# A change to a kernel

A Trainium2 kernel in Tile. Each change is traced through the code before it is run; then its result is given, and at the end why.

## The inputs

From the reference program:

~~~python
D_MODEL = 1024
BATCH = 1
SEQ = 256
DEPTH = 2
N_MIXERS = 2
N_HEADS = 8
HEAD_DIM = D_MODEL // N_HEADS
DIFF_HALF = HEAD_DIM // 2
MOBA_BLOCK = 256
MOBA_TOPK = 3
Q_BLOCK = 128
D_FF = -(-8 * D_MODEL // (3 * 256)) * 256
N_BUCKETS = 32
MAX_EXACT = N_BUCKETS // 2
MAX_DISTANCE = 2048
N_MOBA_LAYERS = (DEPTH + 1) // 2
N_DIFF_LAYERS = DEPTH // 2
RMS_EPS = 1e-6
NEG_INF = -1e30
DEPTH_2 = 1
N_MIXERS_2 = 3
CONF_CONV_WIDTH = 31
POOL_WINDOWS = (2, 4, 8, 16)
POOL_GROUPS = len(POOL_WINDOWS)
POOL_GROUP_DIM = D_MODEL // POOL_GROUPS
SHORT_CONV_WIDTH = 3
FFN_CONV_WIDTH = 3
D_FF_2 = 2816
LN_EPS = 1e-5
N_A = (DEPTH_2 + N_MIXERS_2 - 1) // N_MIXERS_2
N_B = (DEPTH_2 + N_MIXERS_2 - 2) // N_MIXERS_2
N_C = (DEPTH_2 + N_MIXERS_2 - 3) // N_MIXERS_2
_drawn_inputs = setup_inputs
def setup_inputs(seed=0):
    out = dict(first_inputs(seed))
    for name, value in second_inputs(seed + 1).items():
        if name != "x":
            out[name + "_2"] = value
    return out
def setup_inputs(seed=0):
    import zlib
    import numpy as np
    out = dict(_drawn_inputs(seed))
    spreads = {}
    factors = {'mod_b_2': 2.814,
     'norm_pre_mix_2': 5.671,
     'norm_post_mix_2': 6.04,
     'norm_pre_ffn_2': 4.676,
     'norm_post_ffn_2': 6.213,
     'a_pw1_b_2': 8.0,
     'a_dw_b_2': 7.641,
     'a_ln_g_2': 5.156,
     'a_ln_b_2': 8.0,
     'a_pw2_b_2': 8.0,
     'f_dw_b_2': 8.0}
    for name, (base, spread) in spreads.items():
        noise = np.random.default_rng([zlib.crc32(name.encode()), seed]).standard_normal(out[name].shape)
        drawn = base * np.exp(spread * noise) if base else spread * noise
        out[name] = __import__('jax').numpy.asarray(drawn.astype(out[name].dtype))
    for name, factor in factors.items():
        out[name] = (out[name] * factor).astype(out[name].dtype)
    return out
~~~

## The kernel

This version passes the check below.

~~~python
import math
from contextlib import ExitStack
import numpy as np
import concourse.bass as bass
import concourse.tile as tile
from concourse import mybir
from concourse.masks import make_identity
from concourse._compat import with_exitstack
F32 = mybir.dt.float32
F32R = mybir.dt.float32r
AF = mybir.ActivationFunctionType
ALU = mybir.AluOpType
PSUM = bass.MemoryType.PSUM
DRAM = bass.MemoryType.DRAM
P = 128
S = 256
D = 1024
NH = 8
DH = 128
FF = 2816
NK = D // P
EPS = 1e-6
LN_EPS = 1e-5
CW = 31
N_BUCKETS = 32
MAX_DISTANCE = 2048
BIG = 1e30
DVE_TILES = 2
PE_TILES = tuple(range(DVE_TILES, D // P))
UW = S + CW
def bucket_rows():
    exact = N_BUCKETS // 2
    rel = np.maximum(255 - np.arange(384), 0)
    nf = np.maximum(rel, 1).astype(np.float32)
    large = exact + (np.log(nf / np.float32(exact)) / np.float32(math.log(MAX_DISTANCE / exact))
                     * np.float32(N_BUCKETS - exact)).astype(np.int32)
    large = np.minimum(large, N_BUCKETS - 1)
    b = np.where(rel < exact, rel, large)
    return (b[None, :] == np.arange(N_BUCKETS)[:, None]).astype(np.float32)
@with_exitstack
def net(ctx: ExitStack, tc: tile.TileContext, a, out):
    nc = tc.nc
    def pool(name, bufs, **kw):
        return ctx.enter_context(tc.tile_pool(name=name, bufs=bufs, **kw))
    one = pool("one", 1)
    rawp = pool("rawp", 4)
    hlp = pool("hlp", 8)
    coef = pool("coef", 3)
    two = pool("two", 2)
    work = pool("work", 10)
    small = pool("small", 4)
    big = pool("big", 1)
    acc = pool("acc", 4, space=PSUM)
    up = pool("up", 2, space=PSUM)
    tr = pool("tr", 2, space=PSUM)
    dram = pool("dram", 1, space=DRAM)
    newest = {}
    spare = ["v", "oh", "ol"]
    def load(parts):
        if spare:
            raw = big.tile([P, 2048], F32, name="raw0", tag=spare.pop())
        else:
            raw = rawp.tile([P, 2048], F32, name="raw")
        for dst, src in parts(raw):
            nc.sync.dma_start(dst, src)
        return raw
    def parked(*tags):
        rooms = []
        for tag in tags:
            if tag == "q":
                for _ in range(2):
                    t = two.tile([P, 1024], F32R, name="park", tag=tag)
                    rooms.append(t)
            else:
                t = big.tile([P, 2, 1024], F32R, name="park", tag=tag)
                rooms += [t[:, 0, :], t[:, 1, :]]
        return rooms
    def split(raw, blocks=False, rooms=None):
        pieces = []
        for j in range(2):
            r = raw[:, 1024 * j:1024 * j + 1024]
            if rooms:
                h, l = rooms[2 * j], rooms[2 * j + 1]
            else:
                h = hlp.tile([P, 1024], F32R, name="h")
                l = hlp.tile([P, 1024], F32R, name="l")
            if blocks:
                r = raw.rearrange("p (k n) -> p k n", k=8)[:, :, j * P:j * P + P]
                h, l = (t.rearrange("p (k n) -> p k n", k=8) for t in (h, l))
            newest["high"] = nc.scalar.activation(h, r, AF.Copy).ins
            for k in (slice(0, 4), slice(4, 8)) if blocks else (slice(0, 512), slice(512, 1024)):
                newest["split"] = nc.vector.tensor_sub(l[:, k], r[:, k], h[:, k].bitcast(F32)).ins
            pieces.append((h, l))
        return pieces
    def rows_unit(w, k0, c0, rooms=None):
        return split(load(lambda raw: [(
            raw.rearrange("p (k n) -> p k n", k=2),
            w[k0 * P:k0 * P + 256, c0:c0 + 1024].rearrange("(k p) n -> p k n", p=P))]), rooms=rooms)
    def cols_unit(w, c):
        return split(load(lambda raw: [(raw.rearrange("p (k n) -> p k n", k=8),
                                        w[:, c:c + 256].rearrange("(k p) n -> p k n", p=P))]), blocks=True)
    def half_unit(w, q, cols, rooms=None):
        def parts(raw):
            v = raw.rearrange("p (k n) -> p k n", k=4)
            return [(v[:, :, i * 256:i * 256 + 256],
                     w[512 * q:512 * q + 512, c:c + 256].rearrange("(k p) n -> p k n", p=P))
                    for i, c in enumerate(cols)]
        return [tuple(t.rearrange("p (k n) -> p k n", k=2) for t in hl) for hl in split(load(parts), rooms=rooms)]
    def mm3(ps, lh, ll, rh, rl, start, stop):
        nc.tensor.matmul(ps, lh, rh, start=start, stop=False, skip_group_check=True)
        nc.tensor.matmul(ps, lh, rl, start=False, stop=False, skip_group_check=True)
        nc.tensor.matmul(ps, ll, rh, start=False, stop=stop, skip_group_check=True)
    ident = one.tile([P, P], F32, name="ident")
    make_identity(nc, ident)
    ones32 = one.tile([P, 32], F32, name="ones32")
    nc.vector.memset(ones32, 1.0)
    mhalf = one.tile([P, 1], F32, name="mhalf")
    nc.gpsimd.memset(mhalf, -0.5)
    x = one.tile([P, 2, D], F32, name="x")
    def silu_vec(src, name, queue):
        c = one.tile([P, 8], F32, name=name + "_v")
        queue.dma_start(c, src.rearrange("(p k) -> p k", p=P))
        cs = one.tile([P, 8], F32, name=name + "_s")
        nc.scalar.activation(cs, c, AF.Silu)
        return cs
    c1 = silu_vec(a["c"][0], "c1", nc.sync)
    c2 = silu_vec(a["c_2"][0], "c2", nc.gpsimd)
    def halves(t):
        return [t[:, 0:512], t[:, 512:1024]]
    def bcast(vec):
        return bass.AP(tensor=vec.tensor, offset=vec.offset, ap=[[0, P], [1, D]])
    def bcast_coef(vec):
        t = coef.tile([P, D], F32, name="coef")
        nc.sync.dma_start(t, bcast(vec))
        return t
    scratch = dram.tile([18, D], F32, name="scratch")
    bquad = one.tile([P, 256], F32, name="bquad")
    gquad = one.tile([P, 256], F32, name="gquad")
    for t in (bquad, gquad):
        nc.gpsimd.memset(t, 0.0)
    def load_quad(vec, t, queue=nc.sync):
        queue.dma_start(t.rearrange("(g r) n -> g r n", r=32)[:, 0, :], vec.rearrange("(g n) -> g n", g=4))
        return t
    def mod_load(w, j, r, halved=False):
        src = w[:, j * D:j * D + D].rearrange("(p k) n -> p k n", k=8)[:, 2 * r:2 * r + 2, :]
        if halved:
            return load(lambda raw: [(raw[:, 1024 * kk:1024 * kk + 1024], src[:, kk, :]) for kk in range(2)])
        return load(lambda raw: [(raw.rearrange("p (k n) -> p k n", k=2), src)])
    def mod_sum(w, j, c):
        t = None
        for r in range(4):
            raw = mod_load(w, j, r)
            for kk in range(2):
                k = 2 * r + kk
                src = raw[:, 1024 * kk:1024 * kk + 1024]
                if k == 0:
                    t = one.tile([P, D], F32, name="gemv")
                with tc.issue_after(newest["split"]):
                    if k == 0:
                        nc.vector.tensor_scalar(t, src, c[:, 0:1], None, op0=ALU.mult)
                    else:
                        nc.vector.scalar_tensor_tensor(t, src, c[:, k:k + 1], t, op0=ALU.mult, op1=ALU.add)
            yield t if r == 3 else None
    def mod_finish(row, j, g, slot):
        if g is not None:
            gq = load_quad(g, gquad)
            if j % 3 == 1:
                nc.vector.scalar_tensor_tensor(row, row, 1.0, gq, op0=ALU.add, op1=ALU.mult)
            else:
                nc.vector.tensor_mul(row, row, gq)
        nc.sync.dma_start(scratch[slot].rearrange("(g n) -> g n", g=4),
                          row.rearrange("(g r) n -> g r n", r=32)[:, 0, :])
    def quads(ps, c, k, src, start, stop):
        for q in range(4):
            nc.tensor.matmul(ps[32 * q:32 * q + 32, 0:256], c[:, k:k + 1].to_broadcast([P, 32]),
                             src[:, 256 * q:256 * q + 256], start=start, stop=stop,
                             tile_position=(0, 32 * q), skip_group_check=True)
    def mod_vector(w, b, j, g, slot, c):
        bq = load_quad(b[j * D:j * D + D], bquad)
        for t in mod_sum(w, j, c):
            if t is None:
                yield
        ps = tr.tile([P, 512], F32, name="tr")
        for q in range(4):
            nc.tensor.matmul(ps[32 * q:32 * q + 32, 0:256], ones32, t[:, 256 * q:256 * q + 256],
                             start=True, stop=True, tile_position=(0, 32 * q), skip_group_check=True)
        row = work.tile([P, 256], F32, name="row", tag="w")
        nc.vector.tensor_add(row, ps[:, 0:256], bq)
        mod_finish(row, j, g, slot)
        done.add(slot)
        yield
    jobs = []
    for layer in range(3):
        if layer < 2:
            w, b, c = a["ada_w"][layer], a["ada_b"][layer], c1
            gains = [a["norm_g"][layer, i] for i in range(4)]
        else:
            w, b, c = a["mod_w_2"][0], a["mod_b_2"][0], c2
            gains = [a[n][0] for n in ("norm_pre_mix_2", "norm_post_mix_2", "norm_pre_ffn_2", "norm_post_ffn_2")]
        g_of = {0: None, 1: gains[0], 2: gains[1], 3: None, 4: gains[2], 5: gains[3]}
        for j in (1, 0, 2, 4, 3, 5):
            jobs.append((w, b, j, g_of[j], layer * 6 + j, c))
    done = set()
    def background():
        for job in jobs[2:]:
            w, b, j, g, slot, c = job
            yield from mod_vector(w, b, j, g, slot, c)
    bg = background()
    plan = {"left": 0, "slots": 0, "skip": 0}
    def bg_plan(steps, slots, skip=0):
        plan.update(left=steps, slots=slots, skip=skip)
    def bg_step():
        if plan["skip"]:
            plan["skip"] -= 1
            return
        if plan["slots"] <= 0:
            return
        n = -(-plan["left"] // plan["slots"])
        plan["slots"] -= 1
        plan["left"] -= n
        for _ in range(n):
            next(bg, None)
    def fetch(layer, j):
        slot = layer * 6 + j
        while slot not in done:
            next(bg)
        return bcast_coef(scratch[slot])
    def first_norm(T):
        bias = [bquad, gquad]
        gain = work.tile([P, 256], F32, name="gain", tag="w")
        nc.gpsimd.memset(gain, 0.0)
        for i, t in enumerate(bias):
            load_quad(jobs[i][1][jobs[i][2] * D:jobs[i][2] * D + D], t, nc.scalar)
        load_quad(jobs[0][3], gain, nc.scalar)
        sums = [acc.tile([P, 512], F32, name="acc") for _ in range(2)]
        cols = []
        for i in range(2):
            w, b, j, g, slot, c = jobs[i]
            for r in range(4):
                raw = mod_load(w, j, r, r == 3)
                if i == 0 and r == 2:
                    for h in range(2):
                        nc.sync.dma_start(x[:, h, :], a["x"][0, h * P:h * P + P, :])
                for kk in range(2):
                    k = 2 * r + kk
                    quads(sums[i], c, k, raw[:, 1024 * kk:1024 * kk + 1024], k == 0, k == 7)
            row = work.tile([P, 256], F32, name="row", tag="w")
            nc.vector.tensor_add(row, sums[i][:, 0:256], bias[i])
            if i == 0:
                nc.vector.scalar_tensor_tensor(row, row, 1.0, gain, op0=ALU.add, op1=ALU.mult)
            ps = up.tile([P, 512], F32, name="up")
            for m in range(2):
                nc.tensor.transpose(ps[:, m * P:m * P + P], row[:, m * P:m * P + P], ident)
            col = small.tile([P, 4, 2], F32, name="col")
            nc.vector.tensor_copy(col, ps[:, 0:256].rearrange("p (m q r) -> p q m r", m=2, q=4)[:, :, :, 0])
            cols.append(col.rearrange("p q m -> p (q m)"))
            if i == 0:
                for h in range(2):
                    ss = small.tile([P, 2], F32, name="ss")
                    src = halves(x[:, h, :])
                    for n in range(2):
                        squares(ss, n, src[n])
                    r = rstd_of(ss)
                    for n in range(2):
                        t = two.tile([P, 512], F32, name="hn")
                        nc.vector.tensor_scalar(t, src[n], r, None, op0=ALU.mult)
                        ps = tr.tile([P, 512], F32, name="tr")
                        for q in range(4):
                            nc.tensor.transpose(ps[:, q * P:q * P + P], t[:, q * P:q * P + P], ident)
                        nc.scalar.activation(nb[:, 4 * n:4 * n + 4, h * P:h * P + P],
                                             ps.rearrange("p (k n) -> p k n", k=4), AF.Copy)
        for k in range(NK):
            v = nb[:, k, :]
            nc.vector.tensor_scalar(v, v, cols[0][:, k:k + 1], None, op0=ALU.mult)
        def shifted(u):
            for k in (2 * u, 2 * u + 1):
                v = nb[:, k, :]
                with ExitStack() as order:
                    if u:
                        order.enter_context(tc.issue_after(newest["high"]))
                    nc.scalar.activation(T[0][:, k, :], v, AF.Identity, bias=cols[1][:, k:k + 1])
                nc.vector.scalar_tensor_tensor(T[1][:, k, :], v, cols[1][:, k:k + 1], T[0][:, k, :].bitcast(F32),
                                               op0=ALU.add, op1=ALU.subtract)
        return shifted
    nb = big.tile([P, NH, S], F32, name="nb")
    def bias_tiles():
        st = hlp.tile([P, 1024], F32, name="stage", tag="h")
        hot, tab, u, flip = st[0:N_BUCKETS, 0:384], st[0:N_BUCKETS, 384:392], st[0:NH, 400:784], st[:, 800:928]
        nc.gpsimd.dma_start(tab, a["rel_bias"])
        nc.gpsimd.dma_start(hot, a["hot"])
        nc.gpsimd.dma_start(flip, a["flip"])
        ps = tr.tile([P, 512], F32, name="tr")
        nc.tensor.matmul(ps[:NH, 0:384], tab, hot, start=True, stop=True)
        nc.vector.tensor_scalar(u, ps[:NH, 0:384], -1.0, None, op0=ALU.mult)
        nc.vector.memset(u[:, 256:384], BIG)
        d = dram.tile([NH, 384], F32, name="biasrows")
        nc.gpsimd.dma_start(d, u)
        tps = []
        for i in range(2):
            tp = hlp.tile([P, 1024], F32, name="toep", tag="l")
            nc.gpsimd.dma_start(tp.rearrange("p (h n) -> p h n", h=4),
                                bass.AP(tensor=d.tensor, offset=d.offset + 4 * 384 * i,
                                        ap=[[1, P], [384, 4], [1, S]]))
            tps.append(tp)
        yield
        for i, tp in enumerate(tps):
            for j in range(2):
                ps = tr.tile([P, 512], F32, name="tr")
                nc.tensor.matmul(ps, flip, tp[:, 512 * j:512 * j + 512], start=True, stop=True)
                nc.scalar.activation(nb[:, 4 * i + 2 * j:4 * i + 2 * j + 2, :].rearrange("p h n -> p (h n)"), ps,
                                     AF.Copy)
        yield
    lam_init = 0.8 - 0.6 * math.exp(-0.3 * 1)
    nlam = one.tile([P, 1], F32, name="nlam")
    def lam_col():
        v = a["diff_lambda"][0]
        t = work.tile([P, 4, 64], F32, name="lamv", tag="w")
        nc.gpsimd.dma_start(t, bass.AP(tensor=v.tensor, offset=v.offset, ap=[[0, P], [64, 4], [1, 64]]))
        e = small.tile([P, 2], F32, name="lame")
        j = work.tile([P, 64], F32, name="lamj", tag="w")
        for i in range(2):
            nc.vector.scalar_tensor_tensor(j, t[:, 2 * i, :], 1.0, t[:, 2 * i + 1, :], op0=ALU.mult, op1=ALU.mult,
                                           accum_out=e[:, i:i + 1])
        ex = small.tile([P, 2], F32, name="lamx")
        nc.scalar.activation(ex, e, AF.Exp)
        df = small.tile([P, 1], F32, name="lamd")
        nc.vector.tensor_sub(df, ex[:, 1:2], ex[:, 0:1])
        nc.vector.tensor_scalar(nlam, df, -lam_init, None, op0=ALU.add)
    vcol = one.tile([P, 41], F32, name="vcol")
    fcol = one.tile([P, 4, 44], F32, name="fcol")
    dcol = one.tile([P, DVE_TILES, CW], F32, name="dcol")
    def columns():
        r1 = two.tile([41, P], F32, name="rowsa", tag="kk")
        at = 0
        for v, n in ((a["a_pw1_b_2"][0], 16), (a["a_dw_b_2"][0], 8), (a["a_ln_g_2"][0], 8),
                     (a["a_ln_b_2"][0], 8), (a["diff_subln_g"][0], 1)):
            nc.sync.dma_start(r1[at:at + n, :], v.rearrange("(k p) -> k p", p=P))
            at += n
        ps = tr.tile([P, 512], F32, name="tr")
        nc.tensor.transpose(ps[:, :41], r1, ident[:41, :41])
        nc.vector.tensor_copy(vcol, ps[:, :41])
        nc.vector.tensor_scalar(vcol[:, 40:41], vcol[:, 40:41], 1.0 - lam_init, None, op0=ALU.mult)
        for i in range(4):
            rf = two.tile([44, P], F32, name="rowsf", tag="kk")
            v = a["f_dw_b_2"][0] if i == 3 else a["f_dw_w_2"][0, i]
            nc.sync.dma_start(rf, v.rearrange("(k p) -> k p", p=P))
            ps = tr.tile([P, 512], F32, name="tr")
            nc.tensor.transpose(ps[:, :44], rf, ident[:44, :44])
            nc.vector.tensor_copy(fcol[:, i, :], ps[:, :44])
        rd = two.tile([CW, DVE_TILES * P], F32, name="rowsd", tag="kk")
        nc.sync.dma_start(rd, a["a_dw_w_2"][0, :, 0:DVE_TILES * P])
        ps = tr.tile([P, 512], F32, name="tr")
        for t in range(DVE_TILES):
            nc.tensor.transpose(ps[:, t * CW:t * CW + CW], rd[:, t * P:t * P + P], ident[:CW, :CW])
        nc.vector.tensor_copy(dcol.rearrange("p t k -> p (t k)"), ps[:, :DVE_TILES * CW])
    sel = one.tile([P, 32], F32, name="sel")
    taps = one.tile([P, 8, 32], F32, name="taps")
    conv_lhs = {}
    def conv_taps():
        w = a["a_dw_w_2"][0]
        for j in range(4):
            rows = slice(32 * j, 32 * j + 32)
            nc.vector.tensor_copy(sel[rows, :], ident[rows, rows])
        for i in range(2):
            r = work.tile([P, 4, 32], F32, name="tapr", tag="w")
            if i == 1:
                nc.vector.memset(r[96:128, 3, :], 0.0)
            for q in range(4):
                m = 4 * i + q
                n = min(4, CW - 4 * m)
                nc.sync.dma_start(r[32 * q:32 * q + 32, 0:n, :],
                                  bass.AP(tensor=w.tensor, offset=w.offset + 4 * m * D, ap=[[32, 32], [D, n], [1, 32]]))
            ps = tr.tile([P, 512], F32, name="tr")
            nc.tensor.transpose(ps[:, 0:P], r.rearrange("p j c -> p (j c)"), ident)
            nc.vector.tensor_copy(taps[:, 4 * i:4 * i + 4, :].rearrange("p m t -> p (m t)"), ps[:, 0:P])
    def conv_weights(ts):
        for t in ts:
            i = PE_TILES.index(t)
            if i < 4:
                if i % 2 == 0:
                    base = big.tile([P, 2, 8, 4, 32], F32, name="dwl", tag=("oh", "ol")[i // 2])
                d = base[:, i % 2]
            elif i == 4:
                d = one.tile([P, 8, 4, 32], F32, name="dwl4", tag="gemv")
            else:
                d = coef.tile([P, 8, 4, 32], F32, name="dwl5", tag="coef")
            for m in range(8):
                nc.vector.tensor_tensor(d[:, m], taps[:, m, 4 * t:4 * t + 4].unsqueeze(2).to_broadcast([P, 4, 32]),
                                        sel[:, None, :].to_broadcast([P, 4, 32]), op=ALU.mult)
            conv_lhs[t] = d
    b_pw1, b_dw, ln_g, ln_b, subg = (vcol[:, i:j] for i, j in ((0, 16), (16, 24), (24, 32), (32, 40), (40, 41)))
    def squares(ss, i, src):
        junk = one.tile([P, 512], mybir.dt.bfloat16, name="junk")
        nc.scalar.activation(junk, src, AF.Square, scale=1.0 / 32, accum_out=ss[:, i:i + 1])
    def rstd_of(ss):
        v = small.tile([P, 1], F32, name="var")
        nc.gpsimd.tensor_scalar(v, ss[:, 0:1], ss[:, 1:2], EPS, op0=ALU.add, op1=ALU.add)
        r = small.tile([P, 1], F32, name="rstd")
        nc.gpsimd.tensor_tensor(r, v, mhalf, op=ALU.pow)
        return r
    def scaled(src, by, tag="hn"):
        ss = small.tile([P, 2], F32, name="ss")
        ts = []
        for n in range(2):
            squares(ss, n, src[n])
            t = two.tile([P, 512], F32, name="hn", tag=tag)
            nc.vector.tensor_mul(t, src[n], by[n])
            ts.append(t)
        return ts, rstd_of(ss)
    def residual(h, ys, gate):
        ts, r = scaled(ys, halves(gate))
        for n in range(2):
            sl = slice(512 * n, 512 * n + 512)
            nc.vector.scalar_tensor_tensor(x[:, h, sl], ts[n], r, x[:, h, sl], op0=ALU.mult, op1=ALU.add)
    def new_T(name):
        th = big.tile([P, NK, S], F32R, name=name + "h")
        tl = big.tile([P, NK, S], F32R, name=name + "l")
        return th, tl
    def norm_T(h, scale, shift, T):
        ts, r = scaled(halves(x[:, h, :]), scale)
        for n, t in enumerate(ts):
            nc.vector.scalar_tensor_tensor(t, t, r, shift[n], op0=ALU.mult, op1=ALU.add)
        for n, t in enumerate(ts):
            ps = tr.tile([P, 512], F32, name="tr")
            for q in range(4):
                nc.tensor.transpose(ps[:, q * P:q * P + P], t[:, q * P:q * P + P], ident)
            v = ps.rearrange("p (k n) -> p k n", k=4)
            dst = [u[:, 4 * n:4 * n + 4, h * P:h * P + P] for u in T]
            nc.scalar.activation(dst[0], v, AF.Copy)
            nc.vector.tensor_sub(dst[1], v, dst[0].bitcast(F32))
    def tok(T, k, h):
        return [t[:, k, h * P:h * P + P] for t in T]
    def rows_matmul(ps, T, unit, k0, h, nk, ns=(0, 1)):
        last = k0 + 2 == nk
        order = [(i, n) for n in ns for i in range(2)] if last else [(i, n) for i in range(2) for n in ns]
        for i, n in order:
            lh, ll = tok(T, k0 + i, h)
            wh, wl = unit[i]
            sl = slice(512 * n, 512 * n + 512)
            mm3(ps[n], lh, ll, wh[:, sl], wl[:, sl], k0 + i == 0, k0 + i == nk - 1)
    def project(T, w, c0, tags=(), between=None, early=0, before=None):
        ps = [[acc.tile([P, 512], F32, name="acc") for _ in range(2)] for _ in range(2)]
        units = []
        for u in range(4):
            if before:
                before(u)
            units.append(rows_unit(w, 2 * u, c0, parked(*tags) if u == 0 else None))
            bg_step()
            if u == 3:
                for e in range(early):
                    rows_matmul(ps[1], T, units[e], 2 * e, 1, NK)
                    between(3 + e)
            rows_matmul(ps[0], T, units[u], 2 * u, 0, NK)
            if between and u < 3:
                between(u)
        yield 0, ps[0]
        for n in range(2):
            for u in range(early, 4):
                rows_matmul(ps[1], T, units[u], 2 * u, 1, NK, (n,))
        yield 1, ps[1]
    def cols_matmul(ps, T, unit, between=None):
        for b, (wh, wl) in enumerate(unit):
            for k in range(NK):
                mm3(ps[:, b, :], wh[:, k, :], wl[:, k, :], T[0][:, k, :], T[1][:, k, :], k == 0, k == NK - 1)
            if between:
                between()
    def lead(T, w, cols, count):
        units, tiles = [], []
        def half(j, h):
            ps = up.tile([P, 512], F32, name="up")
            for i, (wh, wl) in enumerate(units[j]):
                for kk in range(2):
                    k = 2 * i + kk
                    lh, ll = tok(T, k, h)
                    mm3(ps, lh, ll, wh[:, kk, :], wl[:, kk, :], k == 0, k == NK - 1)
            nc.scalar.activation(tiles[j][:, h, :], ps, AF.Copy)
        for j in range(count):
            units.append([pc for q in range(2) for pc in half_unit(
                w, q, [c + 256 * j for c in cols], parked("v", "nb") if j == q == 0 else None)])
            t = two.tile([P, 2, 512], F32, name="led", tag="q")
            tiles.append(t)
            half(j, 0)
        for j in range(count):
            half(j, 1)
            for b in range(2):
                ps = tr.tile([P, 512], F32, name="tr")
                for i in range(2):
                    for h in range(2):
                        c0 = 256 * i + 128 * b
                        nc.tensor.transpose(ps[:, 256 * i + 128 * h:256 * i + 128 * h + 128],
                                            tiles[j][:, h, c0:c0 + 128], ident)
                yield ps.rearrange("p (b n) -> p b n", b=2)
    def col_blocks(T, w, cols, n, count=2):
        yield from lead(T, w, cols, count)
        for j in range(count, n // 2):
            units = [cols_unit(w, c + 256 * j) for c in cols]
            for b in range(2):
                ps = up.tile([P, 512], F32, name="up")
                pv = ps.rearrange("p (b n) -> p b n", b=2)
                cols_matmul(pv, T, [u[b] for u in units])
                yield pv
    def block(diff, h, blk, q, kk, v, T):
        nk = P * (blk + 1)
        qs = slice(blk * P, blk * P + P)
        vs = slice(h * DH, h * DH + DH)
        nc2 = 2 if diff else 1
        ps = [p.tile([P, 512], F32, name=n) for p, n in ((up, "up"), (tr, "tr"))[:nc2]]
        mn = small.tile([P, 2], F32, name="mn")
        sm = small.tile([P, 2], F32, name="sm")
        e = []
        for c in range(nc2):
            rows = slice(64 * c, 64 * c + 64) if diff else slice(0, P)
            nc.tensor.matmul(ps[c][:, 0:nk], q[rows, qs], kk[rows, 0:nk], start=True, stop=True)
        for c in range(nc2):
            s = work.tile([P, nk], F32, name="sc", tag="w")
            nc.vector.tensor_tensor_reduce(out=s, in0=ps[c][:, 0:nk], in1=nb[:, h, S - nk:], scale=1.0, scalar=3.0e38,
                                           op0=ALU.add, op1=ALU.min, accum_out=mn[:, c:c + 1])
            nc.scalar.activation(s, s, AF.Exp, bias=mn[:, c:c + 1], scale=-1.0, accum_out=sm[:, c:c + 1])
            e.append(s)
        r = small.tile([P, 2], F32, name="rs")
        nc.vector.reciprocal(r[:, 0:nc2], sm[:, 0:nc2])
        if diff:
            rl = small.tile([P, 1], F32, name="rl")
            nc.vector.scalar_tensor_tensor(rl, r[:, 1:2], nlam, sm[:, 0:1], op0=ALU.mult, op1=ALU.mult)
            nc.vector.scalar_tensor_tensor(e[0], e[1], rl, e[0], op0=ALU.mult, op1=ALU.add)
        else:
            nc.vector.tensor_scalar(e[0], e[0], r[:, 0:1], None, op0=ALU.mult)
        if h < 6:
            yield
        yield
        pt = tr.tile([P, 512], F32, name="tr")
        for i in range(blk + 1):
            nc.tensor.transpose(pt[:, i * P:i * P + P], e[0][:, i * P:i * P + P], ident)
        et = work.tile([P, nk], F32, name="et", tag="w")
        nc.scalar.activation(et, pt[:, 0:nk], AF.Copy)
        po = up.tile([P, 512], F32, name="up")
        for i in range(blk + 1):
            lr = (v[:, i, vs], et[:, i * P:i * P + P])
            nc.tensor.matmul(po[:, 0:P], *(lr[::-1] if diff else lr), start=i == 0, stop=i == blk)
        if not diff:
            nc.scalar.activation(T[0][:, h, qs], po[:, 0:P], AF.Copy)
            nc.vector.tensor_sub(T[1][:, h, qs], po[:, 0:P], T[0][:, h, qs].bitcast(F32))
            return
        ss = small.tile([P, 1], F32, name="oss")
        junk = one.tile([P, 512], mybir.dt.bfloat16, name="junk")
        nc.scalar.activation(junk[:, 0:128], po[:, 0:P], AF.Square, scale=r[:, 0:1], accum_out=ss)
        var = small.tile([P, 1], F32, name="ovar")
        nc.gpsimd.tensor_scalar(var, ss, 1.0 / DH, EPS, op0=ALU.mult, op1=ALU.add)
        rn = small.tile([P, 1], F32, name="orstd")
        nc.gpsimd.tensor_tensor(rn, var, mhalf, op=ALU.pow)
        o = work.tile([P, P], F32, name="on", tag="w")
        nc.vector.tensor_scalar(o, po[:, 0:P], r[:, 0:1], rn, op0=ALU.mult, op1=ALU.mult)
        yield
        pn = tr.tile([P, 512], F32, name="tr")
        nc.tensor.transpose(pn[:, 0:P], o, ident)
        nc.scalar.activation(T[0][:, h, qs], pn[:, 0:P], AF.Identity, scale=subg)
        nc.vector.scalar_tensor_tensor(T[1][:, h, qs], pn[:, 0:P], subg, T[0][:, h, qs].bitcast(F32),
                                       op0=ALU.mult, op1=ALU.subtract)
    def attention(diff, T, w_qkv, w_o, first):
        v = big.tile([P, 2, D], F32, name="v")
        for h, ps in project(T, w_qkv, 2 * D, ("oh", "ol"), before=first):
            for n in range(2):
                nc.scalar.activation(v[:, h, 512 * n:512 * n + 512], ps[n], AF.Copy)
        if first:
            next(bias)
            lam_col()
        O = new_T("o")
        pairs = []
        flight, waiting = [], []
        def advance(new=None):
            if new is not None:
                flight.append(new)
            for g in flight[::-1] if new is None else [new] + flight[-2::-1]:
                if next(g, flight) is flight:
                    flight.remove(g)
        def heads(i):
            q, kk = pairs[i]
            for blk in range(2):
                for hh in range(2):
                    waiting.append(lambda hh=hh, blk=blk: block(diff, 2 * i + hh, blk, q[:, hh], kk[:, hh], v, O))
        def step():
            if waiting:
                advance(waiting.pop(0)())
            elif flight:
                advance()
        for i in range(4):
            pq = acc.tile([P, 512], F32, name="acc")
            cols_matmul(pq.rearrange("p (b n) -> p b n", b=2), T, cols_unit(w_qkv, 256 * i), step)
            bg_step()
            pv = pq.rearrange("p (b n) -> p b n", b=2)
            q = two.tile([P, 2, S], F32, name="q")
            nc.scalar.activation(q, pv, AF.Copy, scale=-float(DH // (2 if diff else 1)) ** -0.5)
            pk = acc.tile([P, 512], F32, name="acc")
            cols_matmul(pk.rearrange("p (b n) -> p b n", b=2), T, cols_unit(w_qkv, D + 256 * i), step)
            bg_step()
            kk = two.tile([P, 2, S], F32, name="kk")
            nc.scalar.activation(kk, pk.rearrange("p (b n) -> p b n", b=2), AF.Copy)
            pairs.append((q, kk))
            heads(i)
        step()
        def between(u):
            step()
            while u == 3 and (waiting or flight):
                step()
        yield from project(O, w_o, 0, (), between, 1)
    def swiglu(T, w_in, w_out, hooks):
        NCH = FF // 256
        LAG = 2
        ups, ms, hid, downs = {}, {}, {}, {}
        banks = [[acc.tile([P, 512], F32, name="acc") for _ in range(2)] for _ in range(2)]
        def up_load(j):
            ups[j] = [pc for q in range(2) for pc in half_unit(w_in, q, [256 * j, FF + 256 * j],
                                                               parked("v", "q") if j == q == 0 else None)]
        def up_half(j, h):
            ps = up.tile([P, 512], F32, name="up")
            for i, (wh, wl) in enumerate(ups[j]):
                for kk in range(2):
                    k = 2 * i + kk
                    lh, ll = tok(T, k, h)
                    mm3(ps, lh, ll, wh[:, kk, :], wl[:, kk, :], k == 0, k == NK - 1)
            ms[j, h] = gated(ps)
        def gated(ps):
            g = work.tile([P, 256], F32, name="sg", tag="w")
            nc.scalar.activation(g, ps[:, 0:256], AF.Silu)
            m = work.tile([P, 256], F32, name="m", tag="w")
            nc.vector.tensor_mul(m, g, ps[:, 256:512])
            return m
        def parts(v, shape, room=None):
            mh, ml = room or [work.tile(shape, F32R, name=n, tag="w") for n in ("mh", "ml")]
            nc.scalar.activation(mh, v, AF.Copy)
            nc.vector.tensor_sub(ml, v, mh.bitcast(F32))
            return mh, ml
        def turn(j, h):
            m = ms.pop((j, h))
            ps = tr.tile([P, 512], F32, name="tr")
            for i in range(2):
                nc.tensor.transpose(ps[:, i * P:i * P + P], m[:, i * P:i * P + P], ident)
            m = parts(ps[:, 0:256].rearrange("p (b n) -> p b n", b=2), [P, 2, P])
            for b in range(2):
                hid[2 * j + b, h] = [t[:, b, :] for t in m]
        def up_cols(j):
            units = [cols_unit(w_in, c + 256 * j) for c in (0, FF)]
            kept = two.tile([P, 2, 2, S], F32R, name="kept", tag="q") if j >= NCH - 2 else None
            for b in range(2):
                ps = up.tile([P, 512], F32, name="up")
                cols_matmul(ps.rearrange("p (b n) -> p b n", b=2), T, [u[b] for u in units])
                m = parts(gated(ps), [P, S], kept and [kept[:, b, i] for i in range(2)])
                for h in range(2):
                    hid[2 * j + b, h] = [t[:, h * P:h * P + P] for t in m]
        def down_half(j, h, ns=(0, 1)):
            for n in ns:
                sl = slice(512 * n, 512 * n + 512)
                for b, (wh, wl) in enumerate(downs[j]):
                    mm3(banks[h][n], *hid[2 * j + b, h], wh[:, sl], wl[:, sl],
                        j == 0 and b == 0, j == NCH - 1 and b == 1)
        for j in range(LAG):
            up_load(j)
            up_half(j, 0)
        for j in range(LAG):
            up_half(j, 1)
            turn(j, 0)
            turn(j, 1)
        late = []
        for d in range(NCH):
            ahead = range(d + LAG, min(d + LAG + 1 + (d == NCH - 4), NCH)) if d != NCH - 3 else ()
            for j in ahead:
                up_cols(j)
                bg_step()
                if j in hooks:
                    hooks[j]()
            downs[d] = rows_unit(w_out, 2 * d, 0)
            down_half(d, 0)
            if d < NCH - 3:
                down_half(d, 1)
            else:
                late.append(d)
            bg_step()
        yield 0, banks[0]
        for n in range(2):
            for d in late:
                down_half(d, 1, (n,))
        yield 1, banks[1]
    def conformer(T, w1, w2, b2):
        lw = conv_lhs
        ud = dram.tile([D, UW], F32, name="ud")
        us = {}
        z = None
        for t, pv in enumerate(col_blocks(T, w1, [0, D], NK)):
            if t == 0:
                z = big.tile([P, NK, S], F32, name="z", tag="nb")
            if t == 4:
                conv_weights(PE_TILES[4:])
            sg = work.tile([P, S], F32, name="sg", tag="w")
            nc.scalar.activation(sg, pv[:, 1, :], AF.Sigmoid, bias=b_pw1[:, 8 + t:9 + t])
            if t in PE_TILES:
                u = two.tile([P, UW], F32, name="up", tag="kk")
            else:
                if not us:
                    ub = big.tile([P, DVE_TILES, UW], F32, name="ud", tag="v")
                u = us[t] = ub[:, t, :]
            nc.gpsimd.memset(u[:, 0:CW - 1], 0.0)
            nc.gpsimd.memset(u[:, S + CW - 1:], 0.0)
            nc.vector.scalar_tensor_tensor(u[:, CW - 1:S + CW - 1], pv[:, 0, :], b_pw1[:, t:t + 1], sg,
                                           op0=ALU.add, op1=ALU.mult)
            if t in PE_TILES:
                nc.sync.dma_start(ud[t * P:t * P + P, :], u)
        def conv_dve(ts):
            for t in ts:
                nc.scalar.activation(z[:, t, :], us[t][:, 0:S], AF.Identity, scale=dcol[:, t, 0:1],
                                     bias=b_dw[:, t:t + 1])
            for i in range(1, CW):
                for t in ts:
                    nc.vector.scalar_tensor_tensor(z[:, t, :], us[t][:, i:i + S], dcol[:, t, i:i + 1], z[:, t, :],
                                                   op0=ALU.mult, op1=ALU.add)
        ends = {}
        def conv_pe(t, h):
            ur = hlp.tile([P, 4, P + 28], F32, name="ur", tag="hl"[t % 2])
            for j in range(4):
                src = ud[t * P:t * P + P, h * P + j:]
                nc.sync.dma_start(ur[32 * j:32 * j + 32], bass.AP(tensor=ud.tensor, offset=src.offset,
                                                                ap=[[UW, 32], [32 * UW, 4], [1, P + 28]]))
            ps = acc.tile([P, 512], F32, name="acc")
            for m in range(8):
                for g in range(4):
                    mm = nc.tensor.matmul(ps[32 * g:32 * g + 32, 0:P], lw[t][:, m, g, :], ur[:, g, 4 * m:4 * m + P],
                                          start=m == 0, stop=m == 7, tile_position=(0, 32 * g), skip_group_check=True)
            ends[t, h] = mm.ins
            nc.scalar.activation(z[:, t, h * P:h * P + P], ps[:, 0:P], AF.Identity, bias=b_dw[:, t:t + 1])
        G = new_T("t")
        def ln_stats(h):
            hs = slice(h * P, h * P + P)
            pss = []
            st = small.tile([P, 2, 6], F32, name="bst")
            for n in range(2):
                ps = tr.tile([P, 512], F32, name="tr")
                for q in range(4):
                    with tc.issue_after(ends[max(PE_TILES[0], min(PE_TILES[-1], 4 * n + q + 2)), h]):
                        nc.tensor.transpose(ps[:, q * P:q * P + P], z[:, 4 * n + q, hs], ident)
                nc.vector.bn_stats(st[:, n, :], ps)
                pss.append(ps)
            mv = small.tile([P, 2], F32, name="bmv")
            nc.vector.bn_aggr(mv, st)
            var = small.tile([P, 1], F32, name="var")
            nc.gpsimd.tensor_scalar(var, mv[:, 1:2], LN_EPS, None, op0=ALU.add)
            r = small.tile([P, 1], F32, name="rstd")
            nc.gpsimd.tensor_tensor(r, var, mhalf, op=ALU.pow)
            ts = []
            for n in range(2):
                t = two.tile([P, 512], F32, name="hn")
                nc.vector.tensor_scalar(t, pss[n], mv[:, 0:1], r, op0=ALU.subtract, op1=ALU.mult)
                ts.append(t)
            return ts
        def ln_apply(h, ts):
            hs = slice(h * P, h * P + P)
            for n, t in enumerate(ts):
                ps = up.tile([P, 512], F32, name="up")
                sv = two.tile([P, 4, P], F32, name="sv", tag="kk")
                for q in range(4):
                    nc.tensor.transpose(ps[:, q * P:q * P + P], t[:, q * P:q * P + P], ident)
                for q in range(4):
                    k = 4 * n + q
                    nc.scalar.activation(sv[:, q, :], ps[:, q * P:q * P + P], AF.Silu, scale=ln_g[:, k:k + 1],
                                         bias=ln_b[:, k:k + 1])
                dst = [g[:, 4 * n:4 * n + 4, hs] for g in G]
                nc.scalar.activation(dst[0], sv, AF.Copy)
                nc.vector.tensor_sub(dst[1], sv, dst[0].bitcast(F32))
        conv_dve(range(DVE_TILES))
        for t in PE_TILES:
            conv_pe(t, 0)
        ts = ln_stats(0)
        for t in PE_TILES[:3]:
            conv_pe(t, 1)
        ln_apply(0, ts)
        for t in PE_TILES[3:]:
            conv_pe(t, 1)
        ts = []
        def between(u):
            if u == 0:
                ts.extend(ln_stats(1))
            elif u == 2:
                ln_apply(1, ts)
        bb = two.tile([P, D], F32, name="bb", tag="q")
        nc.sync.dma_start(bb, bcast(b2))
        for h, ps in project(G, w2, 0, (), between):
            ys = []
            for n in range(2):
                y = two.tile([P, 512], F32, name="y", tag="kk")
                nc.vector.tensor_add(y, ps[n], bb[:, 512 * n:512 * n + 512])
                ys.append(y)
            yield h, ys
    def conv_ffn(T, w_up, w_down):
        NT = FF // P
        banks = [[acc.tile([P, 512], F32, name="acc") for _ in range(2)] for _ in range(2)]
        hid, downs = {}, {}
        blocks = col_blocks(T, w_up, [0, FF], NT)
        def up_tile(t):
            pv = next(blocks)
            zz = two.tile([P, 2, S], F32, name="zz", tag="q")
            for b in range(2):
                f = b * 22 + t
                nc.scalar.activation(zz[:, b, :], pv[:, b, :], AF.Identity, scale=fcol[:, 2, f:f + 1],
                                     bias=fcol[:, 3, f:f + 1])
                for i in range(2):
                    lag = 2 - i
                    nc.vector.scalar_tensor_tensor(zz[:, b, lag:], pv[:, b, 0:S - lag], fcol[:, i, f:f + 1],
                                                   zz[:, b, lag:], op0=ALU.mult, op1=ALU.add)
            g = work.tile([P, 256], F32, name="sg", tag="w")
            nc.scalar.activation(g, zz[:, 0, :], AF.Silu)
            m = work.tile([P, 256], F32, name="m", tag="w")
            nc.vector.tensor_mul(m, g, zz[:, 1, :])
            mh = work.tile([P, S], F32R, name="mh", tag="w")
            ml = work.tile([P, S], F32R, name="ml", tag="w")
            nc.scalar.activation(mh, m, AF.Copy)
            nc.vector.tensor_sub(ml, m, mh.bitcast(F32))
            hid[t] = (mh, ml)
        def down_half(t, h, ns=(0, 1)):
            mh, ml = (m[:, h * P:h * P + P] for m in hid[t])
            wh, wl = downs[t // 2][t % 2]
            for n in ns:
                sl = slice(512 * n, 512 * n + 512)
                mm3(banks[h][n], mh, ml, wh[:, sl], wl[:, sl], t == 0, t == NT - 1)
        late = []
        LAG = 2
        for t in range(NT + LAG):
            if t < NT:
                up_tile(t)
                bg_step()
            d = t - LAG
            if d >= 0:
                if d % 2 == 0:
                    downs[d // 2] = rows_unit(w_down, d, 0)
                down_half(d, 0)
                if d < NT - 4:
                    down_half(d, 1)
                else:
                    late.append(d)
        yield 0, banks[0]
        for n in range(2):
            for d in late:
                down_half(d, 1, (n,))
        yield 1, banks[1]
    T = new_T("t")
    shifted = first_norm(T)
    bias = bias_tiles()
    next(bias)
    hooks = ({4: columns, 6: conv_taps}, {5: lambda: conv_weights(PE_TILES[0:2]), 7: lambda: conv_weights(PE_TILES[2:4])})
    stages = []
    for layer in range(2):
        w_qkv, w_o = ((a["moba_w_qkv"][0], a["moba_w_o"][0]), (a["diff_w_qkv"][0], a["diff_w_o"][0]))[layer]
        stages.append((layer, 2, lambda T, l=layer, q=w_qkv, o=w_o: attention(l == 1, T, q, o, None if l else shifted)))
        stages.append((layer, 5, lambda T, l=layer: swiglu(T, a["ffn_w_in"][l], a["ffn_w_out"][l], hooks[l])))
    stages.append((2, 2, lambda T: conformer(T, a["a_pw1_w_2"][0], a["a_pw2_w_2"][0], a["a_pw2_b_2"][0])))
    stages.append((2, 5, lambda T: conv_ffn(T, a["f_up_w_2"][0], a["f_down_w_2"][0])))
    plans = ((12, 10, 2), (16, 17), (12, 12), (20, 17), (0, 0), (4, 4, 4))
    for i, (layer, gate, run) in enumerate(stages):
        bg_plan(*plans[i])
        for h, ys in run(T):
            if h == 0:
                g = fetch(layer, gate)
                if i + 1 < len(stages):
                    l2, j2 = (layer, 3) if gate == 2 else (layer + 1, 0)
                    scale, shift = halves(fetch(l2, j2 + 1)), halves(fetch(l2, j2))
                    T = new_T("o" if i == 4 else "t")
            residual(h, ys, g)
            if i + 1 < len(stages):
                norm_T(h, scale, shift, T)
            else:
                for n in range(2):
                    sl = slice(512 * n, 512 * n + 512)
                    nc.sync.dma_start(out[0, h * P:h * P + P, sl], x[:, h, sl])
_INS = ["x", "c", "rel_bias", "ada_w", "ada_b", "norm_g", "moba_w_qkv", "moba_w_o", "diff_w_qkv", "diff_w_o",
        "diff_lambda", "diff_subln_g", "ffn_w_in", "ffn_w_out", "c_2", "mod_w_2", "mod_b_2", "norm_pre_mix_2",
        "norm_post_mix_2", "norm_pre_ffn_2", "norm_post_ffn_2", "a_pw1_w_2", "a_pw1_b_2", "a_dw_w_2", "a_dw_b_2",
        "a_ln_g_2", "a_ln_b_2", "a_pw2_w_2", "a_pw2_b_2", "f_up_w_2", "f_dw_w_2", "f_dw_b_2", "f_down_w_2"]
def kernel(**inputs):
    import concourse.bacc as _bacc
    from concourse.bass_utils import run_bass_kernel_spmd as _run
    nc = _bacc.Bacc("TRN2", target_bir_lowering=False, num_devices=1)
    arrays, aps = {}, {}
    host = {n: np.ascontiguousarray(inputs[n]) for n in _INS}
    host["hot"] = bucket_rows()
    host["flip"] = np.ascontiguousarray(np.eye(P, dtype=np.float32)[::-1])
    for n, v in host.items():
        arrays[f"in_{n}_dram"] = v
        aps[n] = nc.dram_tensor(f"in_{n}_dram", v.shape, mybir.dt.from_np(v.dtype), kind="ExternalInput").ap()
    out = nc.dram_tensor("out_0_dram", (1, S, D), F32, kind="ExternalOutput").ap()
    with tile.TileContext(nc) as tc:
        net(tc, aps, out)
    r = _run(nc, [arrays], core_ids=[0])
    return r.results[0]["out_0_dram"]
~~~

## The check

Each version is built for the chip and then run in the instruction-level simulator with its race detector on. The run must end, and the outputs must be finite and agree with the reference within bounds. A version can fail by a data race, a semaphore race, a deadlock, NaN or inf, wrong values, a read of memory that it has not written, or a refusal by the build. The simulator fills memory that was never written with NaN and refuses most reads of bytes that still belong to an earlier tile. Tile gives a tile its slot at its first write; tiles of one tag take their slots in the order in which the code first writes them, while other ready work may be reordered; a deadlock over slots is found when the kernel is built.

## Change 1, to the kernel above

~~~diff
--- before.py
+++ after.py
@@ -851,7 +851,7 @@
         stages.append((layer, 5, lambda T, l=layer: swiglu(T, a["ffn_w_in"][l], a["ffn_w_out"][l], hooks[l])))
     stages.append((2, 2, lambda T: conformer(T, a["a_pw1_w_2"][0], a["a_pw2_w_2"][0], a["a_pw2_b_2"][0])))
     stages.append((2, 5, lambda T: conv_ffn(T, a["f_up_w_2"][0], a["f_down_w_2"][0])))
-    plans = ((12, 10, 2), (16, 17), (12, 12), (20, 17), (0, 0), (4, 4, 4))
+    plans = ((12, 10, 2), (30, 17), (0, 0), (20, 17), (0, 0), (4, 4, 4))
     for i, (layer, gate, run) in enumerate(stages):
         bg_plan(*plans[i])
         for h, ys in run(T):
~~~

### Trace

1. The diff has one hunk. `plans` entry 1 (`swiglu`, layer 0) goes from `(16, 17)` to `(30, 17)`, and entry 2 (`attention`, layer 1) goes from `(12, 12)` to `(0, 0)`. It alters when `next(bg)` runs, and so the trace position of the `gemv`, `raw`, `bquad`, `gquad`, `tr` and `scratch` accesses in `mod_vector`. No shape or operand changes.

2. Steps per job. `mod_sum` yields four times. For r = 0, 1, 2 it yields None and `mod_vector` yields. At r = 3 the code goes on through `done.add(slot)` to the last `yield`. One job is thus 4 steps, and `jobs[2:]` holds 16 jobs, 64 steps. The order of slots is 2,4,3,5, then 7,6,8,10,9,11, then 13,12,14,16,15,17.

3. Are all planned steps taken? Layer 0 attention calls `bg_step` 4 times in `project`, 8 times in the head loop and 4 times in the last `project`, 16 in all. Skip 2 and slots 10 fit, so 12 steps run. `swiglu` calls it for j = 2..10 (9) and for d = 0..10 (11), 20 calls, so 17 slots fit. With left 30: 30/17 rounds up to 2, giving 13 trips of 2 and 4 trips of 1, in total 30. Stage 3 with 20 over 17 also spends all 20.

4. Are the fetched rows done in time? Old totals after each stage: 12, 28, 40, 60, 60, 64. New totals: 12, 42, 42, 62, 62, 64. After 42, slots up to 11 are done, so stage 1 (5,7,6) and stage 2 (8,10,9) find their rows without forcing steps in `fetch`. After 62, fifteen jobs are done (up to 15), covering 11,13,12 and then 14,16,15. The values requested are all there.

5. The new totals are not multiples of 4. At 42, job 13 stands after r = 1; at 62, job 17 stands after r = 1. What does a suspended job hold? `t = one.tile([P, D], F32, name="gemv")` is first written at k = 0, and its later writes at k = 4..7 and its reads by the four `ones32` matmuls come only in the remaining steps. Pool `one` has bufs 1, so the single `gemv` slot stays taken.

6. During stage 2 job 13 holds that slot. Does layer 1 attention use tag `gemv`? Its tiles have tags `v`, `oh`, `ol`, `q`, `kk`, `w` and so on. None is `gemv`, so that suspension closes harmlessly; stage 3 resumes it with r = 2.

7. During stage 4 job 17 holds it. `conformer` runs `conv_weights(PE_TILES[4:])` at t == 4, with PE_TILES = (2,...,7), so t = 6 has i == 4: `d = one.tile([P, 8, 4, 32], F32, name="dwl4", tag="gemv")`. Its first write, the `tensor_tensor` for m = 0, needs the slot of job 17's `gemv`. In the old totals 60 is fifteen whole jobs and the slot could be freed; here it cannot until job 17 ends.

8. Could job 17 end first through reordering? Stage 4 has plan (0, 0), and its `fetch` calls for 14, 16, 15 take no step. Stage 5 has `(4, 4, 4)`: four skips, then r = 2 is traced after `up_tile(4)`. Its `raw` tile is later in tag order than the conformer's `project` raws and the raws of `conv_ffn`'s `lead`. Its Vector instructions also sit behind `tc.issue_after(newest["split"])`, where the newest split then belongs to a `conv_ffn` weight unit.

9. Can that split happen without dwl4? `conv_pe(6, 0)` reads `lw[6]`, so `z[:, 6, :]` waits on dwl4. `ln_stats` transposes z, `ln_apply` writes G from it, and `project(G, w2, ...)` needs G. Its four units fill 8 `h` and 8 `l` tiles, the whole of `hlp`, until those matmuls read them. Stage 5's later splits need `h`/`l` slots after them, and `lead`'s first unit uses `parked("v", "nb")`, where `nb` is held by z. With splits stalled, four `rawp` slots cannot advance to job 17's r = 2 raw either.

10. The cycle is therefore closed: dwl4 waits for job 17's `gemv`; its last accesses wait for stage 5 splits; these wait for `project`; that waits for G, z and dwl4. Tracking adds the waits faithfully, so no race or stale read appears in place of the wait.

11. The remaining places: `bquad` of job 17 is read only at its end, and nothing between reloads it. The `coef` tiles are fetched at the same stage boundaries as before. Neither adds a fault.

12. Weighing: the rows are all ready, but the split of job 17 around the conformer makes a circular slot wait on every schedule. The forecast is a deadlock over slot `gemv`, found while the kernel is built.

Verdict before the run: it deadlocks (chance of passing: 4 in 100).

### Result

The version deadlocked.

~~~text
DeadlockException: Deadlock detected!
Tile dwl4_7678 (needed by I-7679, InstTensorTensor from kernel.py::388) is waiting for a slot of tag 'gemv' of pool 'one' (bufs=1); all of that tag's slots are held by gemv_7155.
Tile h_8553 (needed by I-8555, InstActivation from kernel.py::90) is waiting for a slot of tag 'h' (without tag= or offset=, a tile's tag is its name) of pool 'hlp' (bufs=8); all of that tag's slots are held by h_8482, h_8487, h_8529, h_8534, ur_8115, ur_8216, ur_8294, ur_8396.
Tile coef_8631 (needed by I-8632, InstDMACopy from kernel.py::134) is waiting for a slot of tag 'coef' (without tag= or offset=, a tile's tag is its name) of pool 'coef' (bufs=3); all of that tag's slots are held by coef_8627, coef_8629, dwl5_7687.
Tile park_8780 (needed by I-8787, InstActivation from kernel.py::90) is waiting for a slot of tag 'nb' of pool 'big' (bufs=1); all of that tag's slots are held by z_7538.
Tile raw_8830 (needed by I-8831, InstDMACopy from kernel.py::65) is waiting for a slot of tag 'raw' (without tag= or offset=, a tile's tag is its name) of pool 'rawp' (bufs=4); all of that tag's slots are held by raw_8551, raw_8599, raw_8781, raw_8790.
If the tiles on a line above must be live at the same time, raise bufs= for their tag or give some of them another tag.
  line 887, in kernel: with tile.TileContext(nc) as tc:
~~~

## Trying a fix

Step 7 found this: dwl4_7678 waits for the only `gemv` slot, held by gemv_7155, the unfinished job 17. Entry 1 took 30 steps where 16 + 12 = 28 were moved. A repair must bring the total before `conformer` to 60; 28 also leaves no job open around stage 2.

~~~diff
--- before.py
+++ after.py
@@ -852,5 +852,5 @@
     stages.append((2, 2, lambda T: conformer(T, a["a_pw1_w_2"][0], a["a_pw2_w_2"][0], a["a_pw2_b_2"][0])))
     stages.append((2, 5, lambda T: conv_ffn(T, a["f_up_w_2"][0], a["f_down_w_2"][0])))
-    plans = ((12, 10, 2), (30, 17), (0, 0), (20, 17), (0, 0), (4, 4, 4))
+    plans = ((12, 10, 2), (28, 17), (0, 0), (20, 17), (0, 0), (4, 4, 4))
     for i, (layer, gate, run) in enumerate(stages):
         bg_plan(*plans[i])
~~~

Totals become 12, 40, 40, 60, 60, 64, whole jobs of four steps at every boundary, so `gemv` is free for dwl4 and job 17 starts only in `conv_ffn`. Rows up to slot 11 are ready before layer 1 attention. The risk is tag `w` in the first `swiglu`, where seven jobs now finish, each with one `row`; the first eleven trips match the failed build, which named no wait there. Chance of passing: 93 in 100.

The patched version passed the check.

The pass confirms that 28 steps in the first `swiglu` build and run cleanly, though the patched version was not run on a chip. It cures the fault and adds no ordering. It gives up two of the fourteen steps that the change added to entry 1. Lowering entry 3 from 20 to 18 would also bring the total to 60 and keep the 30, but no run tested that. The statement above that a repair must reach 60 is too strict: the slot is free at any total that leaves no job half done there, 64 for example, though no run tested that either.

## Why change 1 failed

Pool `one` has bufs=1, and `conv_weights` takes its fifth tile with `tag="gemv"`. No background job may therefore be half done when `conformer` starts, because plan `(0, 0)` gives it no step there to finish. The rule comes from the code and the message. Before the change the total at that point was 60, fifteen whole jobs, which alone kept the slot free.

On a chip. The build stops while the instructions are being ordered, so no program exists and nothing reaches a chip.

The trace in hindsight. The forecast was right, for the right cause. Steps 5 and 7 decided it: the total is not a multiple of 4, so a job keeps `gemv` open across `conformer`.

Step 9 is false where it says "Its four units fill 8 `h` and 8 `l` tiles, the whole of `hlp`". In the message, the eight `h` slots hold four `h` tiles, likely two units, and four `ur` tiles. The next `h` tile is already waiting. The stall therefore comes earlier than that step says, and the cycle still closes.

The message confirms that z holds `nb` and that the four `raw` slots run out. The wait on `coef`, one slot of which dwl5_7687 holds, was not traced.

To carry over. When step counts of a suspended background generator change, recompute its running total at each stage and check whether a half-done job still holds a slot that a later stage needs before the job's last access to that tile. A tag with one slot is the plainest case.
